# A change to a kernel

A Trainium2 kernel in raw Bass for eight cores. Each change is traced through the code before it is run; then its result is given, and at the end why.

## The inputs

From the reference program:

~~~python
D_MODEL = 1024
BATCH = 8
SEQ = 2048
DEPTH = 4
DEC_BATCH = 128
DEC_SEQ = 8
PAST_LEN = 16384
PAGE_SIZE = 128
E_MIX = 2 * D_MODEL
HEAD_DIM = 128
W_A = 6 * HEAD_DIM
W_B = 4 * HEAD_DIM
W_C = E_MIX - W_A - W_B
N_HEADS_A = W_A // HEAD_DIM
CHUNK = 128
POOL_WINDOWS = (2, 4, 8, 16)
N_POOL_GROUPS = len(POOL_WINDOWS)
POOL_GW = W_B // N_POOL_GROUPS
POOL_BUF = max(POOL_WINDOWS) - 1
CONV_W = 3
CONV_BUF = CONV_W - 1
EPS = 1e-6
IN_WIDTHS = (W_A, W_A, W_A, W_B, W_B, W_C, W_C, W_C, W_C)
IN_TOTAL = sum(IN_WIDTHS)
IN_SPLITS = tuple(int(s) for s in np.cumsum(IN_WIDTHS)[:-1])
kernel_name = "hymba_style_gmlp_pool_shortconv_decode_step"
def setup_inputs(seed: int = 0) -> dict:
    key = jax.random.key(seed)
    ks = jax.random.split(key, 16)
    f = jnp.float32
    nrm = lambda k, s: jax.random.normal(k, s, dtype=f)
    return {
        "x_prompt": nrm(ks[0], (BATCH, SEQ, D_MODEL)),
        "x_sample": nrm(ks[1], (DEC_BATCH, DEC_SEQ, D_MODEL)),
        "state_pool": nrm(ks[2], (DEPTH, DEC_BATCH, POOL_BUF, W_B)),
        "state_conv": nrm(ks[3], (DEPTH, DEC_BATCH, CONV_BUF, W_C)) * 0.5,
        "pre_norm_g": 1.0 + 0.05 * nrm(ks[4], (DEPTH, D_MODEL)),
        "w_in": nrm(ks[5], (DEPTH, D_MODEL, IN_TOTAL)) * D_MODEL ** -0.5,
        "v_norm_g": 1.0 + 0.05 * nrm(ks[6], (DEPTH, W_A)),
        "w_spatial": nrm(ks[7], (DEPTH, N_HEADS_A, CHUNK, CHUNK)) * CHUNK ** -0.5,
        "b_spatial": 1.0 + 0.1 * nrm(ks[8], (DEPTH, N_HEADS_A, CHUNK)),
        "w_pool_group": nrm(ks[9], (DEPTH, N_POOL_GROUPS, POOL_GW, POOL_GW)) * POOL_GW ** -0.5,
        "pool_scale": 1.0 + 0.1 * nrm(ks[10], (DEPTH, W_B)),
        "conv_w": nrm(ks[11], (DEPTH, CONV_W, W_C)) * CONV_W ** -0.5,
        "w_out": nrm(ks[12], (DEPTH, E_MIX, D_MODEL)) * E_MIX ** -0.5,
        "post_norm_g": 1.0 + 0.05 * nrm(ks[13], (DEPTH, D_MODEL)),
    }
~~~

## The kernel

This version passes the check below. Parts that the changes do not touch are left out, as marked.

~~~python
import numpy as np
from contextlib import ExitStack
import concourse.bass as bass
import concourse.mybir as mybir
from concourse.bass_utils import run_bass_kernel_spmd
F32 = mybir.dt.float32
BF16 = mybir.dt.bfloat16
AF = mybir.ActivationFunctionType
ALU = mybir.AluOpType
DEPTH = 4
D = 1024
SEQ = 2048
NCORE = 8
SB = 16
ST = 8
WA, WB, WC = 768, 512, 768
EPS = 1e-6
OFF_U, OFF_V, OFF_ZA, OFF_P, OFF_ZB, OFF_XC, OFF_BG, OFF_CG, OFF_ZC = (
    0, 768, 1536, 2304, 2816, 3328, 4096, 4864, 5632)
POOL_W = (2, 4, 8, 16)
HB = 15
NT = 17
NTOK = NT * 128
CHUNKS = [(0, 512), (512, 512), (1024, 512), (1536, 512), (2048, 128)]
NCH = 5
# ... lines 26 to 32 stand in the diff
    cols = []
    for gi in GI_ORDER:
        cols += [("p", gi, OFF_P + gi * 128), ("zb", gi, OFF_ZB + gi * 128)]
    for h in range(6):
        cols += [("za", h, OFF_ZA + h * 128), ("u", h, OFF_U + h * 128)]
    for c in range(6):
        cols += [("zc", c, OFF_ZC + c * 128), ("cg", c, OFF_CG + c * 128),
                 ("xc", c, OFF_XC + c * 128), ("bg", c, OFF_BG + c * 128)]
    return cols
TILE_COLS = tile_columns()
def host_consts():
# ... lines 44 to 48 left out
    for gi, w in enumerate(POOL_W):
        fac[:, gi, :] = w / np.minimum(np.arange(16) + 1, w)
    return cb.reshape(128, 256), np.ascontiguousarray(fac.reshape(128, 64))
class Res:
    __slots__ = ("w", "r")
    def __init__(self):
        self.w = None
        self.r = {}
# ... lines 57 to 70 left out
def toks_of(rs):
    out = []
    for r in rs:
        if r.w is not None:
            out.append(r.w)
        out.extend(r.r.values())
    return out
def emit(q, fn, reads=(), writes=(), dsem=None, extra=()):
    deps = {}
    def add(tok):
        if tok is None:
            return
        s, v = tok
        k = id(s)
        if k in SHARED:
            v = SHARED[k].count
        if k not in deps or deps[k][1] < v:
            deps[k] = (s, v)
    for r in reads:
        add(r.w)
    for w in writes:
        add(w.w)
        for tok in w.r.values():
            add(tok)
    for tok in extra:
        add(tok)
    for k, (s, v) in deps.items():
        if q.is_pe and s is q.sem:
            continue
        if q.waited.get(k, 0) >= v:
            continue
        q.h.wait_ge(s, v)
        q.waited[k] = v
    ins = fn(q.h)
    if dsem is not None:
        dsem.count += 16
        ins.then_inc(dsem.sem, 16)
        tok = (dsem.sem, dsem.count)
    else:
        q.count += 1
        ins.then_inc(q.sem, 1)
        tok = (q.sem, q.count)
    for w in writes:
        w.w = tok
        w.r = {}
    for r in reads:
        k = id(tok[0])
        if k not in r.r or r.r[k][1] < tok[1]:
            r.r[k] = tok
    return tok
def build_nc():
    nc = bass.Bass("TRN2", target_bir_lowering=False)
    def din(name, shape):
        return nc.dram_tensor(name, list(shape), F32, kind="ExternalInput").ap()
    def dout(name, shape):
        return nc.dram_tensor(name, list(shape), F32, kind="ExternalOutput").ap()
    x_in = din("x_in", [NT, 128, D])
    sp_in = din("sp_in", [DEPTH, 128, 4 * SB * 23])
# ... lines 129 to 135 left out
    w_sp = din("w_sp", [DEPTH, 128, 768])
    w_spd = din("w_spd", [DEPTH, 128, 768])
    w_pg = din("w_pg", [DEPTH, 128, 512])
# ... lines 139 to 141 left out
    cstb_d = din("cstb", [128, 256])
    fac_d = din("fac", [128, 64])
    y_o = dout("y_o", [NT, 128, D])
    nsp_p = dout("nsp_p", [DEPTH, 128, 4 * HB])
    nsc_p = dout("nsc_p", [DEPTH, 128, 12])
    nsp_s = dout("nsp_s", [DEPTH, 128, 4 * SB * 23])
    nsc_s = dout("nsc_s", [DEPTH, 128, 6 * SB * 10])
    vs_o = dout("vs_o", [DEPTH, 128, WA])
    x_mid = nc.dram_tensor("x_mid", [NT, 128, D], F32, kind="Internal").ap()
    with ExitStack() as es:
        E = es.enter_context
        def sb(name, shape, dt):
            return E(nc.sbuf_tensor("sb_" + name, list(shape), dt))
        PE = Q(nc.tensor, E(nc.semaphore("s_pe")), is_pe=True)
        ACT = Q(nc.scalar, E(nc.semaphore("s_act")))
        DVE = Q(nc.vector, E(nc.semaphore("s_dve")))
        POOL = Q(nc.gpsimd, E(nc.semaphore("s_pool")))
        SP = Q(nc.sync, E(nc.semaphore("s_sp")))
        all_dsems = []
        def mk_dsem(name, shared=False):
            d = DSem(E(nc.semaphore(name)), shared)
            all_dsems.append(d)
            return d
        ps = E(nc.psum_tensor("ps", [128, 4096], F32))
        bank_res = [Res() for _ in range(8)]
# ... lines 167 to 172 stand in the diff
        stp = sb("stp", [128, 4, HB], F32)
        stc = sb("stc", [128, 6, 2], F32)
        wmt = sb("wmt", [128, 6, 128], BF16)
        bdt = sb("bdt", [128, 6, 128], BF16)
        wpg = sb("wpg", [128, 4, 128], BF16)
        pre_bc = sb("pre_bc", [128, D], F32)
        post_bc = sb("post_bc", [128, D], F32)
        vb_bc = sb("vb_bc", [128, WA], F32)
# ... lines 181 to 209 stand in the diff
        d_wout = [mk_dsem(f"d_wo{i}") for i in range(16)]
# ... lines 211 to 218 stand in the diff
                p += 1
            if p + n > 8:
                p = 0
            st["bank"] = p + n
            return p
        def alloc_ar(n=1):
            p = st["ar"]
            if p + n > NAR or p < st["lo"]:
                p = st["lo"]
            st["ar"] = p + n
            return p
        def alloc_stat():
            p = st["stat"]
            st["stat"] = (p + 1) % 8
            return p
        def bank(b, n=512):
            return ps[:, 512 * b:512 * b + n]
        def s16(ap):
            return ap.rearrange("p (s k) -> p s k", k=ST)
        slot_res = [Res() for _ in range(NSLOT)]
        slot_owner = [None] * NSLOT
# ... lines 240 to 246 stand in the diff
            a = pending[0]
            n = a.n
            pos = ring_pos[0]
            if pos + n > NSLOT:
                if any(slot_owner[s] is not None for s in range(pos, NSLOT)):
                    return False
                pos = 0
            if any(slot_owner[s] is not None for s in range(pos, pos + n)):
                return False
            pending.pop(0)
            a.slots = list(range(pos, pos + n))
            a.res = [slot_res[s] for s in a.slots]
            for s in a.slots:
                slot_owner[s] = a
            ring_pos[0] = pos + n
            flat = ring[:, pos * 1024:(pos + n) * 1024]
            a.ap = flat.rearrange("p (k e) -> p k e", k=8)
            if n == 1:
                emit(POOL, lambda g: g.dma_start(out=flat, in_=a.src), writes=a.res, dsem=d_ring[pos])
# ... lines 266 to 272 stand in the diff
                     writes=[r], dsem=d_wv[k], extra=ex)
                a.kres.append(r)
            return True
        def pump():
            while ring_try():
                pass
        def release(a):
            for s in a.slots:
                slot_owner[s] = None
            pump()
        def need(a):
            while not hasattr(a, "slots"):
                assert ring_try(), "weight ring deadlock"
            return a
        W = []
# ... lines 288 to 299 left out
        def act(out, in_, func, reads, writes, scale=1.0, accum=None):
            kw = {}
            if accum is not None:
                kw["accum_out"] = accum
            return emit(ACT, lambda a: a.activation(out=out, in_=in_, func=func, scale=scale, **kw),
                        reads=reads, writes=writes)
        def tt(out, in0, in1, op, reads, writes):
            return emit(DVE, lambda v: v.tensor_tensor(out=out, in0=in0, in1=in1, op=op),
                        reads=reads, writes=writes)
        def stt(out, in0, scalar, in1, op0, op1, reads, writes):
            return emit(DVE, lambda v: v.scalar_tensor_tensor(out=out, in0=in0, scalar=scalar, in1=in1,
                                                              op0=op0, op1=op1),
                        reads=reads, writes=writes)
        def sp_dma(out, in_, reads, writes, dsem):
            return emit(SP, lambda s_: s_.dma_start(out=out, in_=in_), reads=reads, writes=writes, dsem=dsem)
        def pool_dma(out, in_, writes, dsem):
            return emit(POOL, lambda g: g.dma_start(out=out, in_=in_), writes=writes, dsem=dsem)
        def rstd(si):
            col = stats[:, si:si + 1]
            emit(POOL, lambda g: g.tensor_scalar(out=col, in0=col, scalar1=EPS, scalar2=None, op0=ALU.add),
                 reads=[R_stat[si]], writes=[R_stat[si]])
# ... lines 321 to 359 stand in the diff
                    ins = pe.transpose(out=pb[:, k * 128:(k + 1) * 128], in_=hbuf[:, hb, k * 128:(k + 1) * 128],
# ... lines 361 to 425 stand in the diff
                        if ci == 0:
                            emit(DVE, lambda v: v.memset(cur[:, 0:16], 0.0), writes=rc)
                        else:
                            prv = pbuf[(ci - 1) % 2]
                            act(cur[:, 0:16], prv[:, 512:528], AF.Copy, reads=[R_pc[(ci - 1) % 2]], writes=rc)
                        act(cur[:, 16:528], bank(b), AF.Copy, reads=[bank_res[b]], writes=rc)
# ... lines 432 to 438 stand in the diff
                            ini = 0.0 if ci == 0 else ar[:, prevS[0], 511:512]
                            rds = rc + ([] if ci == 0 else [R_ar[prevS[0]]])
                            emit(DVE, lambda v: v.tensor_tensor_scan(
                                out=S, data0=cur[:, 16:528], data1=cur[:, 16 - w:528 - w], initial=ini,
# ... lines 443 to 450 stand in the diff
                    else:
                        P = psmp[:, gi]
                        rs = [R["samp"]]
# ... lines 454 to 489 stand in the diff
                wz, wu = need(W[l][("za", h)]), need(W[l][("u", h)])
# ... lines 491 to 514 stand in the diff
                    if ci < 4:
                        bia = bb.unsqueeze(1).to_broadcast([128, nj, 128])
                        tt(so.rearrange("p (n t) -> p n t", t=128), bank(b, n).rearrange("p (n t) -> p n t", t=128),
                           bia, ALU.add, [bank_res[b], R["vb"]], [R_ar[sbb]])
# ... lines 519 to 550 stand in the diff
                        rc = [R_pc[ci % 2]]
                        rd = R_pc if ci % 2 else rc
                        if ci == 0:
                            emit(DVE, lambda v: v.memset(cxb[:, 0:2], 0.0), writes=[R_pc[0]])
                        elif ci == 2:
                            emit(DVE, lambda v: v.tensor_copy(cxb[:, 0:2], cxb[:, 1024:1026]), reads=[R_pc[1]],
                                 writes=[R_pc[0]])
                        tt(cxb[:, o + 2:o + 514], bank(b), ar[:, cg, :], ALU.mult, [bank_res[b], R_ar[cg]], rc)
                        taps = [cxb[:, o + i:o + i + 512] for i in range(3)]
                        yv = ar[:, y, :]
                        if ci == 3:
                            emit(DVE, lambda v: v.tensor_copy(stc[:, c, :], cxb[:, 1024:1026]), reads=rc,
                                 writes=[R["stc"]])
                    else:
                        rd = rc = [R["samp"]]
                        X = csmp[:, c]
                        tt(X[:, :, 2:10], s16(bank(b, n)), s16(ar[:, cg, 0:n]), ALU.mult, [bank_res[b], R_ar[cg]], rc)
                        taps = [X[:, :, i:i + 8] for i in range(3)]
                        yv = s16(ar[:, y, 0:n])
                    emit(ACT, lambda a_: a_.activation(out=yv, in_=taps[0], func=AF.Copy, scale=cw[:, 0:1]),
                         reads=list(rd) + [R["convw"]], writes=[R_ar[y]])
                    for t_ in (1, 2):
# ... lines 573 to 666 stand in the diff
            if l == 0:
                mask_small()
            a_stage(l)
            if not last:
                load_spatial(l + 1)
                load_vb(v_g[l + 1])
# ... lines 673 to 690 stand in the diff
_CACHE = {}
def kernel(x_prompt, x_sample, state_pool, state_conv, pre_norm_g, w_in, v_norm_g,
           w_spatial, b_spatial, w_pool_group, pool_scale, conv_w, w_out, post_norm_g):
    f = lambda a: np.ascontiguousarray(np.asarray(a, dtype=np.float32))
    x_prompt, x_sample, state_pool, state_conv = map(f, (x_prompt, x_sample, state_pool, state_conv))
    pre_norm_g, w_in, v_norm_g, w_spatial, b_spatial = map(f, (pre_norm_g, w_in, v_norm_g, w_spatial, b_spatial))
# ... lines 697 to 700 left out
    L = DEPTH
    cstb, fac = host_consts()
    bc = lambda a: np.ascontiguousarray(np.broadcast_to(a[:, None, :], (L, 128, a.shape[1])))
    wk = w_in.reshape(L, 8, 128, -1)
    w_v = f(wk[:, :, :, OFF_V:OFF_V + WA].transpose(0, 2, 1, 3)).reshape(L, 128, 8 * WA)
    w_t = np.empty((L, len(TILE_COLS), 128, 8, 128), np.float32)
    for i, (_, _, c0) in enumerate(TILE_COLS):
        w_t[:, i] = wk[:, :, :, c0:c0 + 128].transpose(0, 2, 1, 3)
    w_t = w_t.reshape(L, len(TILE_COLS), 128, 1024)
    w_sp = f(w_spatial.transpose(0, 3, 1, 2)).reshape(L, 128, 768)
    w_spd = np.zeros((L, SB, ST, 6, SB, ST), np.float32)
    for s in range(SB):
        w_spd[:, s, :, :, s, :] = w_spatial[:, :, :ST, :ST].transpose(0, 3, 1, 2)
    w_spd = w_spd.reshape(L, 128, 768)
# ... lines 715 to 733 left out
    res = run_bass_kernel_spmd(nc, in_maps, core_ids=list(range(NCORE)))
    rs = res.results
# ... lines 736 to 739 left out
    nsp_p = np.stack([a.transpose(0, 3, 2, 1).reshape(L, HB, WB) for a in g("nsp_p", (L, 128, 4, HB))], axis=1)
    nsc_p = np.stack([a.transpose(0, 3, 2, 1).reshape(L, 2, WC) for a in g("nsc_p", (L, 128, 6, 2))], axis=1)
# ... lines 742 to 746 left out
    return tuple(np.ascontiguousarray(a.astype(np.float32)) for a in (y_p, y_s, nsp_p, nsc_p, nsp_s, nsc_s, vs))
~~~

## The check

Each version is built for the chip and then run in the instruction-level simulator with its race detector on. The run must end, and the outputs must be finite and agree with the reference within bounds. A version can fail by a data race, a semaphore race, a deadlock, NaN or inf, wrong values, a read of memory that it has not written, or a refusal by the build. The simulator fills memory that was never written with NaN and refuses most reads of bytes that still belong to an earlier tile. The race detector takes semaphore waits and drains, with what follows from them, as order. Queue order serves between TensorE's matmuls and transposes, except in the row-tile case below; on another engine it does not order a compute instruction's write after an earlier compute instruction's read, whatever the distance. It also counts as data races, when nothing orders them, two engines on one PSUM bank and 32-partition quadrant, reads included; two matmuls from different row tiles of one tiling mode into one bank and quadrant; and two Pool instructions in which different Q7 cores both read or both write the same 16 partitions, the cores being counted from each operand's start partition. A wait on an engine's compute instruction covers its earlier compute instructions. Most reads of SBUF or PSUM bytes last written under another tensor's name are refused, padding included.

## Change 1, to the kernel above

~~~diff
--- before.py
+++ after.py
@@ -26,7 +26,9 @@
 GI_ORDER = (3, 2, 1, 0)
 NSLOT = 8
 NAR = 12
-NHB = 3
+NHB = 4
+OUT_ORDER = (16,) + tuple(range(16))
+VLAG = 3
 PW = 16 + 512
 CW = 2 + 1024
 def tile_columns():
@@ -167,6 +169,7 @@
         cstb = sb("cstb", [128, 2, 128], BF16)
         fac = sb("fac", [128, 4, 16], F32)
         neghalf = sb("neghalf", [128, 1], F32)
+        warm = sb("warm", [128, 1], F32)
         pscale = sb("pscale", [128, DEPTH * 4], F32)
         convw = sb("convw", [128, DEPTH * 6 * 3], F32)
         stats = sb("stats", [128, 8], F32)
@@ -181,29 +184,42 @@
         samp = sb("samp", [128, 4 * SB * 23], F32)
         pcx = sb("pcx", [128, max(2 * PW, CW)], F32)
         hbuf = sb("hbuf", [128, NHB, D], BF16)
-        hT = sb("hT", [128, 8, NTOK], BF16)
-        mix = sb("mix", [128, 16, NTOK], BF16)
+        big = sb("big", [128, 24, NTOK], BF16)
         wout = sb("wout", [128, 16, D], BF16)
         ring = sb("ring", [128, NSLOT * 1024], BF16)
         ar = sb("ar", [128, NAR, 512], F32)
-        vn = mix[:, 10:16, :].rearrange("p k t -> p (k t)").rearrange("p (j c) -> p j c", c=WA)
         psmp = samp[:].rearrange("p (g s k) -> p g s k", g=4, s=SB)
         csmp = samp[:, 0:6 * SB * 10].rearrange("p (c s k) -> p c s k", c=6, s=SB)
         pbuf = [pcx[:, i * PW:(i + 1) * PW] for i in range(2)]
         cxb = pcx[:, 0:CW]
         R = {n: Res() for n in (
             "cstb", "fac", "neghalf", "pscale", "convw", "wmt", "bdt", "wpg", "pre", "post", "vb",
-            "samp", "stp", "stc")}
+            "samp", "stp", "stc", "warm")}
         R_pc = [Res(), Res()]
         R_hb = [Res() for _ in range(NHB)]
-        R_hT = [Res() for _ in range(NT)]
-        R_mix = [[Res() for _ in range(NCH)] for _ in range(16)]
-        R_vn = [Res() for _ in range(NT)]
+        R_big = [[Res() for _ in range(NT)] for _ in range(24)]
         R_ar = [Res() for _ in range(NAR)]
         R_stat = [Res() for _ in range(8)]
         R_xd = [Res() for _ in range(NT)]
         R_wout = [Res() for _ in range(16)]
-        mixc_res = [R_mix[10 + c][i] for c in range(6) for i in range(NCH)]
+        def h0(l):
+            return 8 * (l % 2)
+        def mslot(l, k):
+            return 8 - h0(l) + k if k < 8 else (14 + k if k < 10 else 6 + k)
+        def tiles_of(c0, n):
+            return range(c0 // 128, (c0 + n) // 128)
+        def hT_res(l, c0, n):
+            return [R_big[h0(l) + k][j] for k in range(8) for j in tiles_of(c0, n)]
+        def mix_res(l, k, c0, n):
+            return [R_big[mslot(l, k)][j] for j in tiles_of(c0, n)]
+        def mix_ap(l, k, c0, n):
+            return big[:, mslot(l, k), c0:c0 + n]
+        def vn_ap(j):
+            return big[:, 16:22, j * 128:(j + 1) * 128]
+        def vn_res(j):
+            return [R_big[16 + h][j] for h in range(6)]
+        def h6(ap):
+            return ap.rearrange("p (h c) -> p h c", c=128)
         d_c = {n: mk_dsem("d_" + n) for n in (
             "cstb", "fac", "pscale", "convw", "wmt", "bdt", "wpg", "pre", "post", "vb", "samp")}
         d_ar = [mk_dsem(f"d_ar{i}") for i in range(NAR)]
@@ -211,8 +227,11 @@
         d_ring = [mk_dsem(f"d_r{i}") for i in range(NSLOT)]
         d_wv = [mk_dsem(f"d_wv{i}") for i in range(8)]
         d_xst = [mk_dsem(f"d_x{j}") for j in range(NT)]
+        d_tr = [mk_dsem(f"d_t{i}") for i in range(NHB)]
+        d_x0 = [mk_dsem(f"d_x0{i}") for i in range(8)]
+        d_last = [mk_dsem(f"d_l{i}") for i in range(2)]
         d_out = mk_dsem("d_out", True)
-        st = {"bank": 0, "ar": 0, "stat": 0, "lo": 0}
+        st = {"bank": 0, "ar": 0, "stat": 0, "lo": 0, "hb": 0}
         def alloc_banks(n=1):
             p = st["bank"]
             if n == 2 and p % 2 == 1:
@@ -240,7 +259,7 @@
         ring_pos = [0]
         pending = []
         class WT:
-            pass
+            gate = []
         def ring_try():
             if not pending:
                 return False
@@ -266,7 +285,7 @@
                 return True
             a.ap = flat.rearrange("p (k e) -> p k e", k=8)
             a.kres = []
-            ex = toks_of(a.res)
+            ex = toks_of(a.res) + a.gate
             for k in range(8):
                 r = Res()
                 emit(POOL, lambda g: g.dma_start(out=flat[:, k * WA:(k + 1) * WA], in_=a.src[:, k * WA:(k + 1) * WA]),
@@ -321,39 +340,46 @@
             emit(POOL, lambda g: g.tensor_tensor(out=col, in0=col, in1=neghalf[:], op=ALU.pow),
                  reads=[R_stat[si], R["neghalf"]], writes=[R_stat[si]])
             return col
-        def mm8(b, wa, c0, n):
+        def mm8(l, b, wa, c0, n):
             def f(pe):
                 for k in range(8):
-                    ins = pe.matmul(bank(b, n), lhsT=wa.ap[:, k, :], rhs=hT[:, k, c0:c0 + n],
+                    ins = pe.matmul(bank(b, n), lhsT=wa.ap[:, k, :], rhs=big[:, h0(l) + k, c0:c0 + n],
                                     start=(k == 0), stop=(k == 7))
                 return ins
-            emit(PE, f, reads=[R_hT[c0 // 128 + i] for i in range(n // 128)] + wa.res, writes=[bank_res[b]])
+            emit(PE, f, reads=hT_res(l, c0, n) + wa.res, writes=[bank_res[b]])
         xbufs = {}
-        def load_x(l, j):
-            p = (j % 4) * 2
-            xbufs[j] = p
-            src = x_in[j] if l == 0 else x_mid[j]
-            ap = ar[:, p:p + 2, :].rearrange("p a b -> p (a b)")
-            sp_dma(ap, src, [R_xd[j]], [R_ar[p], R_ar[p + 1]], d_ar[p])
-        def xap(j):
-            p = xbufs[j]
-            return ar[:, p:p + 2, :].rearrange("p a b -> p (a b)"), [R_ar[p], R_ar[p + 1]]
-        def norm_sq(j):
-            x, rx = xap(j)
+        def flat2(t):
+            return t.rearrange("p a b -> p (a b)")
+        def ar_buf(p):
+            return flat2(ar[:, p:p + 2, :]), [R_ar[p], R_ar[p + 1]], d_ar[p]
+        def load_x(l, j, buf, gate=()):
+            xbufs[j] = buf
+            ap, res, ds = buf
+            emit(SP, lambda s_: s_.dma_start(out=ap, in_=x_in[j] if l == 0 else x_mid[j]),
+                 reads=[R_xd[j]], writes=res, dsem=ds, extra=gate)
+        def rstd(si):
+            col = stats[:, si:si + 1]
+            emit(POOL, lambda g: g.tensor_scalar(out=col, in0=col, scalar1=EPS, scalar2=None, op0=ALU.add),
+                 reads=[R_stat[si]], writes=[R_stat[si]])
+            emit(POOL, lambda g: g.tensor_tensor(out=col, in0=col, in1=neghalf[:], op=ALU.pow),
+                 reads=[R_stat[si], R["neghalf"]], writes=[R_stat[si]])
+            return col
+        def norm(j):
+            x, rx, _ = xbufs[j]
             si = alloc_stat()
-            hb = j % NHB
+            hb = st["hb"] = (st["hb"] + 1) % NHB
             act(hbuf[:, hb, :], x, AF.Square, reads=rx, writes=[R_hb[hb], R_stat[si]],
                 scale=float(D) ** -0.5, accum=stats[:, si:si + 1])
             rstd(si)
-            return si
-        def norm_h(j, si):
-            x, rx = xap(j)
-            hb = j % NHB
             stt(hbuf[:, hb, :], x, stats[:, si:si + 1], pre_bc[:], ALU.mult, ALU.mult,
                 reads=rx + [R_stat[si], R["pre"]], writes=[R_hb[hb]])
-        def t_job(j):
-            hb = j % NHB
-            b = alloc_banks()
+            return hb
+        def t_dma(l, j, hb):
+            s0 = h0(l)
+            emit(SP, lambda s_: s_.dma_start_transpose(out=big[:, s0:s0 + 8, j * 128:(j + 1) * 128],
+                                                       in_=hbuf[:, hb, :]),
+                 reads=[R_hb[hb]], writes=hT_res(l, j * 128, 128), dsem=d_tr[hb])
+        def t_pe(l, j, hb, b):
             pb = bank(b).bitcast(BF16)
             def tr(pe):
                 for k in range(8):
@@ -361,65 +387,61 @@
                                        identity=cstb[:, 0, :])
                 return ins
             emit(PE, tr, reads=[R_hb[hb], R["cstb"]], writes=[bank_res[b]])
-            act(hT[:, :, j * 128:(j + 1) * 128], pb.rearrange("p (k t) -> p k t", k=8), AF.Copy,
-                reads=[bank_res[b]], writes=[R_hT[j]])
-        def v_job(l, j):
-            b = alloc_banks(2)
+            s0 = h0(l)
+            src = pb.rearrange("p (k t) -> p k t", k=8)
+            act(big[:, s0:s0 + 8, j * 128:(j + 1) * 128], src, AF.Copy,
+                reads=[bank_res[b]], writes=hT_res(l, j * 128, 128))
+        def v_mm(l, j, b, ks=range(8)):
             wv = W[l]["v"]
-            br = [bank_res[b], bank_res[b + 1]]
-            def vmm(pe, ks):
+            s0 = h0(l)
+            def f(pe):
                 for k in ks:
                     for (c0, n, bo) in ((0, 512, 0), (512, 256, 1)):
-                        ins = pe.matmul(ps[:, 512 * (b + bo):512 * (b + bo) + n],
-                                        lhsT=hT[:, k, j * 128:(j + 1) * 128], rhs=wv.ap[:, k, c0:c0 + n],
-                                        start=(k == 0), stop=(k == 7))
+                        ins = pe.matmul(bank(b + bo, n), lhsT=big[:, s0 + k, j * 128:(j + 1) * 128],
+                                        rhs=wv.ap[:, k, c0:c0 + n], start=(k == 0), stop=(k == 7))
                 return ins
-            if j == 0:
-                for k in range(8):
-                    emit(PE, lambda pe: vmm(pe, (k,)), reads=[R_hT[j], wv.kres[k]] + wv.res, writes=br)
-            else:
-                emit(PE, lambda pe: vmm(pe, range(8)), reads=[R_hT[j]] + wv.kres + wv.res, writes=br)
-            vps = ps[:, 512 * b:512 * b + WA]
+            emit(PE, f, reads=hT_res(l, j * 128, 128) + [wv.kres[k] for k in ks] + wv.res,
+                 writes=[bank_res[b], bank_res[b + 1]])
+        def v_ew(l, j, b):
+            br = [bank_res[b], bank_res[b + 1]]
+            vps = h6(ps[:, 512 * b:512 * b + WA])
             si = alloc_stat()
-            ju = 8 + j % 2
-            act(ar[:, ju, :].bitcast(BF16)[:, 0:WA], vps, AF.Square, reads=br, writes=[R_ar[ju], R_stat[si]],
+            act(vn_ap(j), vps, AF.Square, reads=br, writes=vn_res(j) + [R_stat[si]],
                 scale=float(WA) ** -0.5, accum=stats[:, si:si + 1])
             rs = rstd(si)
-            ex = toks_of(mixc_res) if j == 0 else []
+            vb3 = h6(vb_bc[:])
             if j == NT - 1:
-                sv = 10
-                sap = ar[:, sv:sv + 2, :].rearrange("p a b -> p (a b)")[:, 0:WA]
-                stt(sap, vps, rs, vb_bc[:], ALU.mult, ALU.mult,
-                    reads=br + [R_stat[si], R["vb"]], writes=[R_ar[sv], R_ar[sv + 1]])
-                sp_dma(vs_o[l], sap, [R_ar[sv], R_ar[sv + 1]], [], d_out)
-                emit(DVE, lambda v: v.tensor_copy(vn[:, j, :], sap), reads=[R_ar[sv], R_ar[sv + 1]],
-                     writes=[R_vn[j]])
+                sap = pcx[:, 0:WA]
+                stt(h6(sap), vps, rs, vb3, ALU.mult, ALU.mult, reads=br + [R_stat[si], R["vb"]], writes=R_pc)
+                sp_dma(vs_o[l], sap, R_pc, [], d_out)
+                emit(DVE, lambda v: v.tensor_copy(vn_ap(j), h6(sap)), reads=R_pc, writes=vn_res(j))
             else:
-                emit(DVE, lambda v: v.scalar_tensor_tensor(out=vn[:, j, :], in0=vps, scalar=rs, in1=vb_bc[:],
-                                                           op0=ALU.mult, op1=ALU.mult),
-                     reads=br + [R_stat[si], R["vb"]], writes=[R_vn[j]], extra=ex)
+                stt(vn_ap(j), vps, rs, vb3, ALU.mult, ALU.mult, reads=br + [R_stat[si], R["vb"]], writes=vn_res(j))
         def load_vb(src):
             sp_dma(vb_bc[:], src, [], [R["vb"]], d_c["vb"])
         def load_wpg(l):
-            pool_dma(wpg[:].rearrange("p a b -> p (a b)"), w_pg[l], [R["wpg"]], d_c["wpg"])
+            pool_dma(flat2(wpg[:]), w_pg[l], [R["wpg"]], d_c["wpg"])
         def load_spatial(l):
-            pool_dma(wmt[:].rearrange("p a b -> p (a b)"), w_sp[l], [R["wmt"]], d_c["wmt"])
-            pool_dma(bdt[:].rearrange("p a b -> p (a b)"), w_spd[l], [R["bdt"]], d_c["bdt"])
+            pool_dma(flat2(wmt[:]), w_sp[l], [R["wmt"]], d_c["wmt"])
+            pool_dma(flat2(bdt[:]), w_spd[l], [R["bdt"]], d_c["bdt"])
         def mask_small():
             m = cstb[:, 1, :].unsqueeze(1).to_broadcast([128, 6, 128])
             tt(wmt[:], wmt[:], m, ALU.mult, [R["wmt"], R["cstb"]], [R["wmt"]])
             tt(bdt[:], bdt[:], m, ALU.mult, [R["bdt"], R["cstb"]], [R["bdt"]])
         def wout_piece(l, k):
             pool_dma(wout[:, k, :], w_out[l, k * 128:(k + 1) * 128, :], [R_wout[k]], d_wout[k])
-        def b_stage(l):
+        def b_stage(l, between):
             prevS = [None]
             for gi in GI_ORDER:
                 w = POOL_W[gi]
                 wp, wz = need(W[l][("p", gi)]), need(W[l][("zb", gi)])
-                for ci, (c0, n) in enumerate(CHUNKS):
-                    b = alloc_banks()
-                    mm8(b, wp, c0, n)
-                    dd = mix[:, 6 + gi, c0:c0 + n]
+                order = (0, 1, 2, 4, 3) if between else range(NCH)
+                for pos, ci in enumerate(order):
+                    c0, n = CHUNKS[ci]
+                    b = alloc_banks()
+                    mm8(l, b, wp, c0, n)
+                    dd = mix_ap(l, 6 + gi, c0, n)
+                    rdd = mix_res(l, 6 + gi, c0, n)
                     if ci < 4:
                         cur = pbuf[ci % 2]
                         rc = [R_pc[ci % 2]]
@@ -432,7 +454,7 @@
                         if gi == 0:
                             if ci == 0:
                                 act(cur[:, 15:16], cur[:, 16:17], AF.Copy, reads=rc, writes=rc)
-                            tt(dd, cur[:, 15:527], cur[:, 16:528], ALU.subtract, rc, [R_mix[6 + gi][ci]])
+                            tt(dd, cur[:, 15:527], cur[:, 16:528], ALU.subtract, rc, rdd)
                         else:
                             s = alloc_ar()
                             S = ar[:, s, :]
@@ -443,8 +465,7 @@
                                 op0=ALU.add, op1=ALU.subtract), reads=rds, writes=[R_ar[s]])
                             if ci == 0:
                                 tt(S[:, 0:16], S[:, 0:16], fac[:, gi, :], ALU.mult, [R_ar[s], R["fac"]], [R_ar[s]])
-                            stt(dd, cur[:, 16:528], float(-w), S, ALU.mult, ALU.add, rc + [R_ar[s]],
-                                [R_mix[6 + gi][ci]])
+                            stt(dd, cur[:, 16:528], float(-w), S, ALU.mult, ALU.add, rc + [R_ar[s]], rdd)
                             prevS[0] = s
                         if ci == 3:
                             act(stp[:, gi, :], cur[:, 528 - HB:528], AF.Copy, reads=rc, writes=[R["stp"]])
@@ -454,36 +475,38 @@
                         act(P[:, :, HB:23], s16(bank(b, n)), AF.Copy, reads=[bank_res[b]], writes=rs)
                         d3 = s16(dd)
                         if gi == 0:
-                            tt(d3, P[:, :, HB - 1:22], P[:, :, HB:23], ALU.subtract, rs, [R_mix[6 + gi][ci]])
+                            tt(d3, P[:, :, HB - 1:22], P[:, :, HB:23], ALU.subtract, rs, rdd)
                         else:
-                            src, rsrc, lead, step = P, rs, HB, 1
+                            src, rsrc, step = P, rs, 1
                             while step < w:
                                 q = alloc_ar()
-                                nl = HB if step * 2 > 15 else lead - step
+                                while q == prevS[0]:
+                                    q = alloc_ar()
                                 ln = (w - 2 * step) + ST
                                 o = ar[:, q, 0:SB * ln].rearrange("p (s k) -> p s k", k=ln)
-                                tot = ln + step
-                                base = src.shape[2] - tot
-                                tt(o, src[:, :, base + step:base + tot], src[:, :, base:base + ln], ALU.add,
+                                base = src.shape[2] - (ln + step)
+                                tt(o, src[:, :, base + step:base + step + ln], src[:, :, base:base + ln], ALU.add,
                                    rsrc, [R_ar[q]])
                                 src, rsrc, step = o, [R_ar[q]], step * 2
-                            stt(d3, P[:, :, HB:23], float(-w), src, ALU.mult, ALU.add, rs + rsrc,
-                                [R_mix[6 + gi][ci]])
+                            stt(d3, P[:, :, HB:23], float(-w), src, ALU.mult, ALU.add, rs + rsrc, rdd)
+                    if between and pos in between:
+                        between.pop(pos)()
+                between = {}
                 for ci, (c0, n) in enumerate(CHUNKS):
                     b = alloc_banks()
-                    mm8(b, wz, c0, n)
+                    mm8(l, b, wz, c0, n)
                     gz = alloc_ar()
                     act(ar[:, gz, 0:n], bank(b, n), AF.Silu, reads=[bank_res[b]], writes=[R_ar[gz]])
                     b = alloc_banks()
-                    dd = mix[:, 6 + gi, c0:c0 + n]
-                    rm = R_mix[6 + gi][ci]
+                    dd = mix_ap(l, 6 + gi, c0, n)
+                    rm = mix_res(l, 6 + gi, c0, n)
                     emit(PE, lambda pe: pe.matmul(bank(b, n), lhsT=wpg[:, gi, :], rhs=dd, start=True, stop=True),
-                         reads=[rm, R["wpg"]], writes=[bank_res[b]])
+                         reads=rm + [R["wpg"]], writes=[bank_res[b]])
                     stt(dd, bank(b, n), pscale[:, l * 4 + gi:l * 4 + gi + 1], ar[:, gz, 0:n], ALU.mult, ALU.mult,
-                        reads=[bank_res[b], R_ar[gz], R["pscale"]], writes=[rm])
+                        reads=[bank_res[b], R_ar[gz], R["pscale"]], writes=rm)
                 release(wp)
                 release(wz)
-            sp_dma(nsp_p[l], stp[:].rearrange("p a b -> p (a b)"), [R["stp"]], [], d_out)
+            sp_dma(nsp_p[l], flat2(stp[:]), [R["stp"]], [], d_out)
             sp_dma(nsp_s[l], samp[:], [R["samp"]], [], d_out)
         def a_stage(l):
             for h in range(6):
@@ -491,24 +514,23 @@
                 bb = vb_bc[:, h * 128:(h + 1) * 128]
                 for ci, (c0, n) in enumerate(CHUNKS):
                     b = alloc_banks()
-                    mm8(b, wz, c0, n)
+                    mm8(l, b, wz, c0, n)
                     ga = alloc_ar()
                     act(ar[:, ga, 0:n], bank(b, n), AF.Silu, reads=[bank_res[b]], writes=[R_ar[ga]])
                     b = alloc_banks()
-                    mm8(b, wu, c0, n)
+                    mm8(l, b, wu, c0, n)
                     t1 = alloc_ar()
                     tt(ar[:, t1, 0:n], bank(b, n), ar[:, ga, 0:n], ALU.mult, [bank_res[b], R_ar[ga]], [R_ar[t1]])
                     b = alloc_banks()
-                    j0 = c0 // 128
                     nj = n // 128
                     wsrc = wmt if ci < 4 else bdt
                     def f(pe):
                         for jj in range(nj):
                             ins = pe.matmul(ps[:, 512 * b + jj * 128:512 * b + (jj + 1) * 128],
-                                            lhsT=vn[:, j0 + jj, h * 128:(h + 1) * 128], rhs=wsrc[:, h, :],
-                                            start=True, stop=True)
+                                            lhsT=big[:, 16 + h, c0 + jj * 128:c0 + (jj + 1) * 128],
+                                            rhs=wsrc[:, h, :], start=True, stop=True)
                         return ins
-                    emit(PE, f, reads=[R_vn[j0 + jj] for jj in range(nj)] + [R["wmt"], R["bdt"]],
+                    emit(PE, f, reads=[R_big[16 + h][j] for j in tiles_of(c0, n)] + [R["wmt"], R["bdt"]],
                          writes=[bank_res[b]])
                     sbb = alloc_ar()
                     so = ar[:, sbb, 0:n]
@@ -519,32 +541,33 @@
                     else:
                         bia = bb[:, 0:ST].unsqueeze(1).to_broadcast([128, SB, ST])
                         tt(s16(so), s16(bank(b, n)), bia, ALU.add, [bank_res[b], R["vb"]], [R_ar[sbb]])
-                    tt(mix[:, h, c0:c0 + n], so, ar[:, t1, 0:n], ALU.mult, [R_ar[sbb], R_ar[t1]], [R_mix[h][ci]])
+                    tt(mix_ap(l, h, c0, n), so, ar[:, t1, 0:n], ALU.mult, [R_ar[sbb], R_ar[t1]],
+                       mix_res(l, h, c0, n))
                 release(wz)
                 release(wu)
         def c_stage(l):
-            vn_t = toks_of(R_vn)
             for c in range(6):
                 wz, wc, wx, wb = (need(W[l][(nm, c)]) for nm in ("zc", "cg", "xc", "bg"))
                 if c == 3 and l + 1 < DEPTH:
                     mask_small()
                 if c == 5:
                     st["lo"] = 4
-                    load_x(l, 0)
-                    load_x(l, 1)
+                    load_x(l, OUT_ORDER[0], ar_buf(0))
+                    load_x(l, OUT_ORDER[1], ar_buf(2))
                 lc = l * 6 + c
                 cw = convw[:, lc * 3:lc * 3 + 3]
-                for ci, (c0, n) in enumerate(CHUNKS):
-                    b = alloc_banks()
-                    mm8(b, wz, c0, n)
+                for ci in (4, 0, 1, 2, 3):
+                    c0, n = CHUNKS[ci]
+                    b = alloc_banks()
+                    mm8(l, b, wz, c0, n)
                     gc = alloc_ar()
                     act(ar[:, gc, 0:n], bank(b, n), AF.Silu, reads=[bank_res[b]], writes=[R_ar[gc]])
                     b = alloc_banks()
-                    mm8(b, wc, c0, n)
+                    mm8(l, b, wc, c0, n)
                     cg = alloc_ar()
                     act(ar[:, cg, 0:n], bank(b, n), AF.Copy, reads=[bank_res[b]], writes=[R_ar[cg]])
                     b = alloc_banks()
-                    mm8(b, wx, c0, n)
+                    mm8(l, b, wx, c0, n)
                     y = alloc_ar()
                     if ci < 4:
                         o = (ci % 2) * 512
@@ -573,94 +596,135 @@
                         stt(yv, taps[t_], cw[:, t_:t_ + 1], yv, ALU.mult, ALU.add,
                             list(rd) + [R["convw"], R_ar[y]], [R_ar[y]])
                     b = alloc_banks()
-                    mm8(b, wb, c0, n)
+                    mm8(l, b, wb, c0, n)
                     g = ar[:, gc, 0:n]
                     tt(g, bank(b, n), g, ALU.mult, [bank_res[b], R_ar[gc]], [R_ar[gc]])
-                    emit(DVE, lambda v: v.tensor_tensor(out=mix[:, 10 + c, c0:c0 + n], in0=ar[:, y, 0:n], in1=g,
-                                                        op=ALU.mult),
-                         reads=[R_ar[y], R_ar[gc]], writes=[R_mix[10 + c][ci]], extra=vn_t)
+                    tt(mix_ap(l, 10 + c, c0, n), ar[:, y, 0:n], g, ALU.mult, [R_ar[y], R_ar[gc]],
+                       mix_res(l, 10 + c, c0, n))
                 for a in (wz, wc, wx, wb):
                     release(a)
                 for k in range(c * 4, min(16, c * 4 + 4)):
                     wout_piece(l, k)
             st["lo"] = 0
-            sp_dma(nsc_p[l], stc[:].rearrange("p a b -> p (a b)"), [R["stc"]], [], d_out)
+            sp_dma(nsc_p[l], flat2(stc[:]), [R["stc"]], [], d_out)
             sp_dma(nsc_s[l], samp[:, 0:6 * SB * 10], [R["samp"]], [], d_out)
-        def out_mm(j):
-            ci = min(j // 4, 4)
-            b = alloc_banks(2)
+        def out_mm(l, j, b, halves=(0, 1)):
             def f(pe):
                 for k in range(16):
-                    for half in range(2):
-                        ins = pe.matmul(bank(b + half), lhsT=mix[:, k, j * 128:(j + 1) * 128],
+                    for half in halves:
+                        ins = pe.matmul(bank(b + half), lhsT=mix_ap(l, k, j * 128, 128),
                                         rhs=wout[:, k, half * 512:(half + 1) * 512],
                                         start=(k == 0), stop=(k == 15))
                 return ins
-            emit(PE, f, reads=[R_mix[k][ci] for k in range(16)] + R_wout, writes=[bank_res[b], bank_res[b + 1]])
-            return b
-        def out_ew(l, j, b):
+            emit(PE, f, reads=[R_big[mslot(l, k)][j] for k in range(16)] + R_wout,
+                 writes=[bank_res[b + h] for h in halves])
+        def tm_of(i):
+            t = 8 + (i % 2) * 2
+            return ar[:, t:t + 2, :], [R_ar[t], R_ar[t + 1]]
+        def out_ew(l, j, i, b):
             br = [bank_res[b], bank_res[b + 1]]
             ops_ = ps[:, 512 * b:512 * b + D]
             si = alloc_stat()
-            tm = 8 + (j % 2) * 2
-            rt = [R_ar[tm], R_ar[tm + 1]]
-            tmap = ar[:, tm:tm + 2, :].rearrange("p a b -> p (a b)")
-            act(ar[:, tm, :].bitcast(BF16), ops_, AF.Square, reads=br, writes=rt + [R_stat[si]],
+            tm, rt = tm_of(i)
+            act(tm[:, 0, :].bitcast(BF16), ops_, AF.Square, reads=br, writes=rt + [R_stat[si]],
                 scale=float(D) ** -0.5, accum=stats[:, si:si + 1])
             rs = rstd(si)
-            stt(tmap, ops_, rs, post_bc[:], ALU.mult, ALU.mult, reads=br + [R_stat[si], R["post"]], writes=rt)
-            x, rx = xap(j)
-            tt(x, x, tmap, ALU.add, rx + rt, rx)
+            stt(flat2(tm), ops_, rs, post_bc[:], ALU.mult, ALU.mult, reads=br + [R_stat[si], R["post"]], writes=rt)
+            x, rx, _ = xbufs[j]
+            tt(x, x, flat2(tm), ALU.add, rx + rt, rx)
             sp_dma((y_o if l == DEPTH - 1 else x_mid)[j], x, rx, [R_xd[j]], d_xst[j])
-        AHEAD = 3
-        pool_dma(cstb[:].rearrange("p a b -> p (a b)"), cstb_d, [R["cstb"]], d_c["cstb"])
+        def out_last(l, j, i, b):
+            x, rx, _ = xbufs[j]
+            tm, rt = tm_of(i)
+            cols = [alloc_stat() for _ in range(2)]
+            for half in range(2):
+                out_mm(l, j, b, (half,))
+            for half in range(2):
+                src = bank(b + half)
+                si = cols[half]
+                act(hbuf[:, half, 0:512], src, AF.Square, reads=[bank_res[b + half]],
+                    writes=[R_hb[half], R_stat[si]], scale=float(D) ** -0.5, accum=stats[:, si:si + 1])
+                if half == 0:
+                    emit(POOL, lambda g: g.tensor_scalar(out=stats[:, si:si + 1], in0=stats[:, si:si + 1],
+                                                         scalar1=EPS, scalar2=None, op0=ALU.add),
+                         reads=[R_stat[si]], writes=[R_stat[si]])
+            s0, s1 = (stats[:, si:si + 1] for si in cols)
+            r0, r1 = (R_stat[si] for si in cols)
+            emit(POOL, lambda g: g.tensor_tensor(out=s0, in0=s0, in1=s1, op=ALU.add), reads=[r0, r1], writes=[r0])
+            emit(POOL, lambda g: g.tensor_tensor(out=s0, in0=s0, in1=neghalf[:], op=ALU.pow),
+                 reads=[r0, R["neghalf"]], writes=[r0])
+            for half in range(2):
+                tt(tm[:, half, :], bank(b + half), post_bc[:, half * 512:(half + 1) * 512], ALU.mult,
+                   [bank_res[b + half], R["post"]], [rt[half]])
+            for half in range(2):
+                xh = x[:, half * 512:(half + 1) * 512]
+                stt(xh, tm[:, half, :], s0, xh, ALU.mult, ALU.add, [rt[half], r0, rx[half]], [rx[half]])
+                sp_dma(y_o[j][:, half * 512:(half + 1) * 512], xh, [rx[half]], [], d_last[half])
+        pool_dma(flat2(cstb[:]), cstb_d, [R["cstb"]], d_c["cstb"])
         emit(POOL, lambda g: g.memset(neghalf[:], -0.5), writes=[R["neghalf"]])
-        load_x(0, 0)
+        act(warm[:], neghalf[:], AF.Silu, reads=[R["neghalf"]], writes=[R["warm"]])
+        woutf = flat2(wout[:]).bitcast(F32)
+        bufs0 = [ar_buf(2 * i) for i in range(4)]
+        bufs0 += [(woutf[:, i * D:(i + 1) * D], [R_wout[2 * i], R_wout[2 * i + 1]], d_x0[i]) for i in range(8)]
+        load_x(0, 0, bufs0[0])
         sp_dma(pre_bc[:], pre_g[0], [], [R["pre"]], d_c["pre"])
-        load_x(0, 1)
+        load_x(0, 1, bufs0[1])
+        load_x(0, 2, bufs0[2])
+        load_x(0, 3, bufs0[3])
+        pending[0].gate = [R_ar[0].w]
         ring_try()
         load_vb(v_g[0])
-        load_x(0, 2)
-        load_x(0, 3)
-        for j in range(AHEAD):
-            norm_h(j, norm_sq(j))
-            if j < 2:
-                t_job(j)
-            if j + 4 < NT:
-                load_x(0, j + 4)
+        wv0 = W[0]["v"].kres
+        for j in range(4, 12):
+            load_x(0, j, bufs0[j], [wv0[min(7, j)].w])
+        hbs = {}
+        for j in range(3):
+            t_pe(0, j, norm(j), 6 + j % 2)
+            if j == 1:
+                for k in range(2):
+                    for jj in range(2):
+                        v_mm(0, jj, 2 * jj, (k,))
+        hb3 = norm(3)
+        for k in range(2):
+            v_mm(0, 2, 4, (k,))
+        for k in (2, 3):
+            for jj in range(3):
+                v_mm(0, jj, 2 * jj, (k,))
+        t_pe(0, 3, hb3, 7)
+        for k in (4, 5, 6, 7):
+            for jj in range(3):
+                v_mm(0, jj, 2 * jj, (k,))
+        AHEAD = 4
+        for j in range(4, 3 + AHEAD):
+            t_dma(0, j, norm(j))
+        for jj in range(3):
+            v_ew(0, jj, 2 * jj)
         sp_dma(pscale[:], pscale_d, [], [R["pscale"]], d_c["pscale"])
         sp_dma(fac[:], fac_d.rearrange("p (a b) -> p a b", a=4), [], [R["fac"]], d_c["fac"])
         sp_dma(convw[:], convw_d, [], [R["convw"]], d_c["convw"])
-        pump()
         load_wpg(0)
         load_spatial(0)
-        psv = pscale[:].rearrange("p (l g) -> p l g", g=4)
-        for j in range(NT):
+        st["bank"] = 0
+        for j in range(3, NT):
             i = j + AHEAD
             if i < NT:
-                norm_h(i, norm_sq(i))
-                if i + 4 < NT:
-                    load_x(0, i + 4)
-            v_job(0, j)
-            if j + 2 < NT:
-                t_job(j + 2)
+                if i >= 12:
+                    load_x(0, i, bufs0[i - 12])
+                t_dma(0, i, norm(i))
+            b = alloc_banks(2)
+            v_mm(0, j, b)
+            v_ew(0, j, b)
+        release(W[0]["v"])
+        psv = pscale[:].rearrange("p (l g) -> p l g", g=4)
         for gi, w in enumerate(POOL_W):
             emit(DVE, lambda v: v.tensor_scalar(out=psv[:, :, gi], in0=psv[:, :, gi], scalar1=1.0 / w, scalar2=None,
                                                 op0=ALU.mult), reads=[R["pscale"]], writes=[R["pscale"]])
+        between = {}
         for l in range(DEPTH):
             last = l == DEPTH - 1
-            if l > 0:
-                need(W[l]["v"])
-                for j in range(NT):
-                    v_job(l, j)
-                    if j == 1:
-                        t_job(NT - 2)
-                    if j == 3:
-                        t_job(NT - 1)
-            release(W[l]["v"])
+            sp_dma(samp[:], sp_in[l], [], [R["samp"]], d_c["samp"])
+            b_stage(l, between)
             load_vb(b_sp[l])
-            sp_dma(samp[:], sp_in[l], [], [R["samp"]], d_c["samp"])
-            b_stage(l)
             if not last:
                 load_wpg(l + 1)
             sp_dma(samp[:, 0:6 * SB * 10], sc_in[l], [], [R["samp"]], d_c["samp"])
@@ -673,18 +737,38 @@
                 sp_dma(pre_bc[:], pre_g[l + 1], [], [R["pre"]], d_c["pre"])
             sp_dma(post_bc[:], post_g[l], [], [R["post"]], d_c["post"])
             c_stage(l)
-            for j in range(NT):
-                b = out_mm(j)
-                if j + 2 < NT:
-                    load_x(l, j + 2)
-                if not last and j >= 1:
-                    norm_h(j - 1, norm_sq(j - 1))
-                if not last and j >= 2:
-                    t_job(j - 2)
-                out_ew(l, j, b)
+            def vjob(j, l=l):
+                b = alloc_banks(2)
+                v_mm(l + 1, j, b)
+                v_ew(l + 1, j, b)
+            for i, j in enumerate(OUT_ORDER):
+                if i + 2 < NT:
+                    load_x(l, OUT_ORDER[i + 2], ar_buf(((i + 2) % 4) * 2))
+                b = alloc_banks(2)
+                if last and i == NT - 1:
+                    out_last(l, j, i, b)
+                    continue
+                out_mm(l, j, b)
+                vj = None if last or i < VLAG else OUT_ORDER[i - VLAG]
+                if vj is not None:
+                    if i == VLAG:
+                        need(W[l + 1]["v"])
+                    bv = alloc_banks(2)
+                    v_mm(l + 1, vj, bv)
+                out_ew(l, j, i, b)
+                if vj is not None:
+                    v_ew(l + 1, vj, bv)
+                if not last:
+                    t_dma(l + 1, j, norm(j))
             if not last:
-                norm_h(NT - 1, norm_sq(NT - 1))
-        for dsm in d_xst + [d_out]:
+                tail = OUT_ORDER[NT - VLAG:]
+                vjob(tail[0])
+                def fin(j=tail[2], l=l):
+                    vjob(j)
+                    release(W[l + 1]["v"])
+                between = {1: lambda j=tail[1]: vjob(j), 3: fin}
+            st["ar"] = 2
+        for dsm in d_xst + d_last + [d_out]:
             if dsm.count:
                 nc.sync.wait_ge(dsm.sem, dsm.count)
     return nc
~~~

### Trace

1. The hunks, in the diff's order.
- Constants: NHB goes 3 to 4; OUT_ORDER and VLAG appear.
- New SBUF tensor `warm` [128,1] F32.
- `hT` (8 slots) and `mix` (16 slots) become `big` [128, 24, NTOK]. R_big is kept per slot and 128-token tile, and `h0`/`mslot` swap the halves per layer.
- New semaphores d_tr[4], d_x0[8], d_last[2].
- WT gets `gate`; the v weight DMAs add it to their waits.
- mm8, load_x, norm, t_dma (DMA transpose), t_pe, v_mm and v_ew are rewritten.
- b_stage takes `between` and an optional order (0,1,2,4,3).
- a_stage indexes big slots 16+h; c_stage runs chunk 4 first.
- out_mm, out_ew and out_last: the last tile is split by halves.
- Prologue: x tiles 4 to 11 land in `wout` seen as F32. The v jobs of layer l+1 move into the output loop.

2. Slots of `big`. For even l, h0=0, so hT is 0..7, mix 0..7 is 8..15, mix 8..9 is 22..23, and mix 10..15 is 16..21. For odd l, h0=8 and mix 0..7 is 0..7. Does t_dma(l+1, j) overwrite mix while out_mm(l, j) reads it? For l=0 it writes slots 8..15, tile j. out_mm reads `R_big[mslot(l, k)][j]`, and t_dma has `writes=hT_res(l, j * 128, 128)` on the same Res objects, so the PE token is waited on. v_ew(l+1, j) writes 16..21, also after out_mm of that tile and on the same Res objects.

3. Chunk 3 of the next b_stage. tail = OUT_ORDER[14:17] = 13, 14, 15. Job 13 runs before b_stage, 14 after position 1, 15 after position 3. Chunk 3 sits at position 4 and reads hT tiles 12..15, whose t_dma calls were already emitted. The scan carry for chunk 3 comes from chunk 2: chunk 4 (w=16) allocates four ar slots and skips prevS through `while q == prevS[0]`. pbuf[0] of chunk 2 is untouched, since only j=16 writes pcx in v_ew, and that comes earlier.

4. Ring. Is there room for p and zb while v is still held? v takes 6 slots. Layer 0: v 0..5, p 6, zb 7, then 42 tiles from 0 end at position 2. Layer 1: v 2..7, p 0, zb 1. Then 42 tiles from 2 end at position 4. Layer 2: v wraps to 0..5, p 6, zb 7. Layer 3 repeats layer 1. Layer 0's v is placed in the prologue and its p and zb when that v is released; in layers 1 to 3 the placements of v, p and zb follow c_stage releases, so the assert in `need` is not reached.

5. Prologue PSUM. v_mm for tiles 0, 1, 2 uses bank pairs 0/1, 2/3, 4/5; t_pe uses 6 and 7. Interleaved groups are in different banks, so a start at k=0 clears only its own bank's bits, as the Trainium skill's PSUM page describes (zero region: one 2 KiB bank). Every bank goes through bank_res.

6. x in `wout`. The buffer is 16*1024 BF16 = 8192 F32 = eight pieces of 1024, and piece i covers wout rows 2i and 2i+1, which are the two Res objects listed. Tile 16 reuses bufs0[4] and waits for the readers of tile 4. wout_piece writes R_wout[k] and so waits for the norm reads. d_x0[0] reaches 32 only after 16 was waited on.

7. Semaphores: 5 + 11 + 12 + 16 + 8 + 8 + 17 + 4 + 8 + 2 + 1 = 92, below the 256 on the core, of which some are reserved.

8. SBUF space. Every `sb(` call is printed, so the total can be formed. NHB=4 adds a 2 KiB row; does it still fit? Bytes per partition:
- big 24*2176*2 = 104448
- wout 16*1024*2 = 32768; running 137216
- ring 8*1024*2 = 16384; 153600
- ar 12*512*4 = 24576; 178176
- hbuf 4*1024*2 = 8192; 186368
- pcx 1056*4 = 4224; 190592
- samp 1472*4 = 5888; 196480
- pre_bc and post_bc 8192; 204672
- vb_bc 3072; 207744
- stp 240, stc 48; 208032
- wmt and bdt 3072; 211104
- wpg 1024; 212128
- cstb 512, fac 256; 212896
- neghalf 4, warm 4, pscale 64, convw 288, stats 32; 213288

The Trainium skill's SBUF page gives 224 KiB active per partition less 16 KiB of DMA descriptor scratch, so about 208 KiB (224 less 16 KiB is 212992 bytes). The sum is 296 bytes over, before any padding of the 4-byte tensors.

9. Cross-check against the passing version. hT plus mix there is 8+16 = 24 slots, the same bytes as `big`. hbuf is 6144, and `warm` is absent. The total is 213288 - 2048 - 4 = 211236, which is about 1,600 bytes under the usable space of about 208 KiB. That agrees with its passing. The new hbuf row alone (2048) exceeds this room. Nothing in the diff shrinks a tensor: `vn` was already a view of mix, and NSLOT and NAR are unchanged. All tensors are entered on one ExitStack and live to the end, so no bytes are shared.

10. Could the scratch be absent? The kernel issues Pool DMAs (`g.dma_start`), whose descriptor rings live in that carveout. No printed line sizes it differently: `bass.Bass("TRN2", target_bir_lowering=False)` sets no scratch size.

11. Remaining places. t_dma is issued on SP only, so there is one transposing stream. It is bf16, with 128 partitions and an SBUF destination. out_last adds EPS once to the first half's sum, adds the second half, then applies pow; the halves use separate banks and Res objects. d_last is waited on at the end. c_stage with chunk 4 first touches samp only, and the cxb chain 0..3 is unchanged. v_ew uses vb_bc holding v_g, because load_vb(b_sp[l]) now follows b_stage. No second fault appears.

12. Weighing. The ordering, PSUM use, ring and arithmetic hold on the printed lines. The one fault is capacity: 213288 bytes requested against about 208 KiB, met while the tensors are allocated, ahead of any simulation and on every schedule. The forecast is a refusal by the build for lack of SBUF space. The remaining doubt is whether the builder's limit is exactly 208 KiB.

Verdict before the run: the build refuses it (chance of passing: 22 in 100).

### Result

The version was refused by the build.

~~~text
AssertionError: ran out of SBUF while allocating tensor sb_ar (dt.float32[128, 12, 512]); need 24576B, have 24032B (base=205312, top=229344)
  line 783, in kernel: _CACHE["nc"] = build_nc()
  line 190, in build_nc: ar = sb("ar", [128, NAR, 512], F32)
  line 156, in sb: return E(nc.sbuf_tensor("sb_" + name, list(shape), dt))
~~~

## Why change 1 failed

Another version passed the same check. Against the failing version (the hunks that bear on the fault; one other is left out):

~~~diff
--- before.py
+++ after.py
@@ -183,7 +183,7 @@
         vb_bc = sb("vb_bc", [128, WA], F32)
         samp = sb("samp", [128, 4 * SB * 23], F32)
         pcx = sb("pcx", [128, max(2 * PW, CW)], F32)
-        hbuf = sb("hbuf", [128, NHB, D], BF16)
+        hbuf = sb("hbuf", [128, NHB - 1, D], BF16)
         big = sb("big", [128, 24, NTOK], BF16)
         wout = sb("wout", [128, 16, D], BF16)
         ring = sb("ring", [128, NSLOT * 1024], BF16)
@@ -196,7 +196,8 @@
             "cstb", "fac", "neghalf", "pscale", "convw", "wmt", "bdt", "wpg", "pre", "post", "vb",
             "samp", "stp", "stc", "warm")}
         R_pc = [Res(), Res()]
-        R_hb = [Res() for _ in range(NHB)]
+        R_hb = [Res() for _ in range(NHB - 1)] + [R["samp"]]
+        hbs_ap = [hbuf[:, i, :] for i in range(NHB - 1)] + [samp[:, 0:D // 2].bitcast(BF16)]
         R_big = [[Res() for _ in range(NT)] for _ in range(24)]
         R_ar = [Res() for _ in range(NAR)]
         R_stat = [Res() for _ in range(8)]
@@ -368,22 +369,22 @@
             x, rx, _ = xbufs[j]
             si = alloc_stat()
             hb = st["hb"] = (st["hb"] + 1) % NHB
-            act(hbuf[:, hb, :], x, AF.Square, reads=rx, writes=[R_hb[hb], R_stat[si]],
+            act(hbs_ap[hb], x, AF.Square, reads=rx, writes=[R_hb[hb], R_stat[si]],
                 scale=float(D) ** -0.5, accum=stats[:, si:si + 1])
             rstd(si)
-            stt(hbuf[:, hb, :], x, stats[:, si:si + 1], pre_bc[:], ALU.mult, ALU.mult,
+            stt(hbs_ap[hb], x, stats[:, si:si + 1], pre_bc[:], ALU.mult, ALU.mult,
                 reads=rx + [R_stat[si], R["pre"]], writes=[R_hb[hb]])
             return hb
         def t_dma(l, j, hb):
             s0 = h0(l)
             emit(SP, lambda s_: s_.dma_start_transpose(out=big[:, s0:s0 + 8, j * 128:(j + 1) * 128],
-                                                       in_=hbuf[:, hb, :]),
+                                                       in_=hbs_ap[hb]),
                  reads=[R_hb[hb]], writes=hT_res(l, j * 128, 128), dsem=d_tr[hb])
         def t_pe(l, j, hb, b):
             pb = bank(b).bitcast(BF16)
             def tr(pe):
                 for k in range(8):
-                    ins = pe.transpose(out=pb[:, k * 128:(k + 1) * 128], in_=hbuf[:, hb, k * 128:(k + 1) * 128],
+                    ins = pe.transpose(out=pb[:, k * 128:(k + 1) * 128], in_=hbs_ap[hb][:, k * 128:(k + 1) * 128],
                                        identity=cstb[:, 0, :])
                 return ins
             emit(PE, tr, reads=[R_hb[hb], R["cstb"]], writes=[bank_res[b]])
@@ -655,7 +656,7 @@
                  reads=[r0, R["neghalf"]], writes=[r0])
             for half in range(2):
                 tt(tm[:, half, :], bank(b + half), post_bc[:, half * 512:(half + 1) * 512], ALU.mult,
-                   [bank_res[b + half], R["post"]], [rt[half]])
+                   [bank_res[b + half], R["post"], R_hb[half]], [rt[half]])
             for half in range(2):
                 xh = x[:, half * 512:(half + 1) * 512]
                 stt(xh, tm[:, half, :], s0, xh, ALU.mult, ALU.add, [rt[half], r0, rx[half]], [rx[half]])
~~~

The message's arithmetic decides: `sb_ar` needs 24576 bytes, and 229344 − 205312 = 24032 are left, so it is 544 bytes short. `ar` is allocated last. `NHB = 4` adds one row to `hbuf`, 1024 × 2 = 2048 bytes, and `warm` adds 4, likely padded to 32. `big` only merges `hT` and `mix` (8 + 16 = 24 slots), so nothing shrinks in return. Without the growth, the kernel before the change would end about 1.5 KB below the top.

Hunk 1 returns 2048 bytes, enough for the 544 missing, leaving 1504. Hunk 2 puts the fourth buffer in `samp[:, 0:D // 2].bitcast(BF16)` (512 × 4 = 2048 bytes) under `R["samp"]`, so `emit` orders it against the `samp` loads and stores. Hunk 3 routes the accesses in `norm`, `t_dma` and `t_pe` through `hbs_ap`; `out_last` still writes `hbuf` rows 0 and 1, which exist in both versions. This cures the shortage.

Hunk 4 touches another matter. In the refused `out_last`, `act` (Square) and the DVE `tt` both only read `bank_res[b + half]`, and nothing orders the two. The check counts two engines' reads of one bank and quadrant as a data race. Adding `R_hb[half]` to the `tt` reads makes it wait for the `act`, which writes `R_hb[half]`. Not run in the refused version; the passing version does not have it.

On a chip. The build refuses this version, so no program exists and nothing reaches a chip.

The trace in hindsight. The forecast was right. Step 8 decided it: 213288 unpadded bytes recount correctly, against the SBUF page's 208 KiB. Its "296 bytes over" is before padding; the allocator's shortage is 544. Its top is 32 bytes below 229376, and with the 16 KiB scratch counted below the tensors, the remaining 216 are bytes that the unpadded sum does not hold; rounding to 32 bytes would explain 88 of them (likely), and the printed lines do not explain the rest. The result settles the doubt about the limit.

Step 11 is false: "No second fault appears". `out_last` lets ACT and DVE read one PSUM bank unordered. Step 12 repeats it with "The one fault is capacity"; there are two, the second not run. Step 4 rests on the left-out lines that build `W`.

To carry over. When a change adds a buffer row to a nearly full SBUF, add up every tensor in bytes against usable space. When a split epilogue drops the statistic from its first DVE op, check what still orders that op after the ACT read of the same PSUM bank.
